# A change to a kernel

A Trainium2 kernel in raw Bass. Each change is traced through the code before it is run; then its result is given, and at the end why.

## The inputs

From the reference program:

~~~python
D_MODEL = 1024
BATCH = 1
SEQ = 512
DEPTH = 2
CHUNK = 64
N_EVEN = (DEPTH + 1) // 2
N_ODD = DEPTH // 2
EPS = 1e-6
POOL_WIDTH = D_MODEL // 2
POOL_WINDOWS = (2, 4, 8, 16)
POOL_N_GROUPS = len(POOL_WINDOWS)
POOL_GROUP = POOL_WIDTH // POOL_N_GROUPS
ATT_HEAD_DIM = 64
ATT_HEADS = (D_MODEL // 2) // ATT_HEAD_DIM
ATT_WIDTH = ATT_HEADS * ATT_HEAD_DIM
ATT_PREV_CHUNKS = 8
REL_CLIP = 256
MIX_IN = POOL_WIDTH + 3 * ATT_WIDTH
MIX_OUT = POOL_WIDTH + ATT_WIDTH
SSM_EXPAND = 2
SSM_D_INNER = SSM_EXPAND * D_MODEL
SSM_HEAD_DIM = 64
SSM_HEADS = SSM_D_INNER // SSM_HEAD_DIM
SSM_GROUPS = 8
SSM_HEADS_PER_GROUP = SSM_HEADS // SSM_GROUPS
SSM_D_STATE = 128
SSM_D_CONV = 4
SSM_CONV_DIM = SSM_D_INNER + 2 * SSM_GROUPS * SSM_D_STATE
SSM_IN = SSM_D_INNER + SSM_CONV_DIM + SSM_HEADS
DT_MIN = 0.001
DT_MAX = 0.1
MOE_GROUPS = 4
MOE_EXPERTS_PER_GROUP = 8
MOE_EXPERTS = MOE_GROUPS * MOE_EXPERTS_PER_GROUP
MOE_TOP_K = 2
MOE_D_FF = D_MODEL // 8
N_EVEN_2 = (DEPTH + 1) // 2
def setup_inputs(seed=0):
    out = dict(first_inputs(seed))
    for name, value in second_inputs(seed + 1).items():
        if name != "x":
            out[name + "_2"] = value
    return out
def setup_inputs(seed=0):
    import zlib
    import numpy as np
    out = dict(_drawn_inputs(seed))
    spreads = {}
    factors = {'pool_scale': 3.438,
     'rel_bias': 4.537,
     'ssm_conv_b': 5.634,
     'ssm_norm_w': 2.728,
     'moe_b_group': 6.864,
     'moe_b_expert': 6.677,
     'ev_q_norm_2': 8.0,
     'ev_k_norm_2': 8.0,
     'ev_v_norm_2': 3.865,
     'od_a_re_2': 64.0,
     'od_log_dt_2': 18.171,
     'od_b_re_2': 29.136,
     'od_b_im_2': 28.168,
     'od_c_re_2': 29.672,
     'od_c_im_2': 29.168,
     'ffn_conv_b_2': 3.437,
     'od_a_im_2': 6.325}
    for name, (base, spread) in spreads.items():
        noise = np.random.default_rng([zlib.crc32(name.encode()), seed]).standard_normal(out[name].shape)
        drawn = base * np.exp(spread * noise) if base else spread * noise
        out[name] = __import__('jax').numpy.asarray(drawn.astype(out[name].dtype))
    for name, factor in factors.items():
        out[name] = (out[name] * factor).astype(out[name].dtype)
    return out
~~~

## The kernel

This version passes the check below. Parts that the changes do not touch are left out, as marked.

~~~python
from contextlib import ExitStack
import concourse.bass as bass
from concourse import mybir
F32 = mybir.dt.float32
F32R = mybir.dt.float32r
I32 = mybir.dt.int32
ACT = mybir.ActivationFunctionType
ALU = mybir.AluOpType
AX = mybir.AxisListType
P = 128
SEQ = 512
D = 1024
# ... lines 13 to 19 left out
HD = 64
# ... lines 21 to 24 left out
EXPERTS = 32
# ... lines 26 to 28 left out
SLOTS = -(-(EXPERTS + (2 * SEQ - EXPERTS) // P) // 4) * 4
# ... lines 30 to 46 left out
        self.unit, self.pair, self.bank = 0, 0, 0
        self.u, self.p, self.b = {}, {}, {}
    def step(self, name, units=0, pairs=0, banks=0):
# ... lines 50 to 113 left out
    def wait(self, sem, events=1):
        entry = self._entry(sem)
        entry[0] += events
        self.e.wait_ge(sem, entry[1] + entry[0])
# ... lines 118 to 127 left out
class Loop:
    def __init__(self, engine, times, per):
        self.engine, self.times, self.per = engine, times, per
    def __enter__(self):
        self.fori = self.engine.e.Fori(0, self.times)
        i = self.fori.__enter__()
        self.saved = {}
        for sem, n in self.per.items():
            entry = self.engine._entry(sem)
            self.saved[sem.name] = (entry[0], entry[1])
# ... lines 138 to 140 left out
    def __exit__(self, *exc):
        if exc[0] is None:
            for sem, n in self.per.items():
                entry = self.engine._entry(sem)
                assert entry[0] == n, (sem.name, entry[0], n)
                done, before = self.saved[sem.name]
                entry[0], entry[1] = done + self.times * n, before
        return self.fori.__exit__(*exc)
def column_vectors(t):
    rows = [
# ... lines 151 to 166 left out
    for name, ap in rows:
        at[name] = n
        n += ap.shape[0]
    return rows, at, n
# ... lines 171 to 173 left out
def build(nc, t, out):
    plan = make_plan()
    ctx = ExitStack()
    def sem(name):
        return ctx.enter_context(nc.semaphore(name))
    def sb(name, shape, dt=F32, where=None):
        return (where or ctx).enter_context(nc.sbuf_tensor(name, shape, dt))
# ... lines 181 to 189 left out
    rows, col_at, n_cols = column_vectors(t)
# ... lines 191 to 230 left out
    XTOK = sb("XTOK", [P, NT, D], F32, r)
    ROWS = sb("ROWS", [P, n_row_tiles, P], F32, r)
    REL = sb("REL", [P, 640], F32, r)
    GAP0 = sb("GAP0", [P, 40 * 256 - HEADS * SEQ - NT * D - n_row_tiles * P - 640], F32, r)
    ADA_A = sb("ADA_A", [P, 2, 2, D], F32, r)
    ADA_SUM0 = sb("ADA_SUM0", [P, D], F32, r)
    ADA_B = sb("ADA_B", [P, 2, 2, D], F32, r)
    ADA_SUM2 = sb("ADA_SUM2", [P, D], F32, r)
    GAP1 = sb("GAP1", [P, 4 * P], F32, r)
    ADA_SUM1 = sb("ADA_SUM1", [P, D], F32, r)
# ... lines 241 to 246 left out
    S0 = sb("S0", [P, 2, TRI], F32, r)
    PT0 = sb("PT0", [P, 2, TRI], F32, r)
    U = sb("U", [P, 4, SEQ], F32, r)
    POOLED = sb("POOLED", [P, 4, SEQ], F32, r)
    PSCR = sb("PSCR", [P, 2, SEQ], F32, r)
    POOL_W = sb("POOL_W", [P, 4, P], F32, r)
    r.close()
    r = region()
# ... lines 255 to 262 stand in the diff
    GH = sb("GH", [P, 2, KD, P], F32R, r)
# ... lines 264 to 271 stand in the diff
    ROUTER_WL = sb("ROUTER_WL", [P, KD, GROUPS + EXPERTS], F32R, r)
    LOGIT = sb("LOGIT", [P, NT, GROUPS + EXPERTS], F32, r)
    GATE = sb("GATE", [P, 12, NT, EPG], F32, r)
    ESEL = sb("ESEL", [P, NT, GROUPS, EPG], F32, r)
    MASK = sb("MASK", [P, 2, NT, EXPERTS], F32, r)
    BOTH = sb("BOTH", [P, NT, EXPERTS], F32, r)
    SHARE = sb("SHARE", [P, 2, NT], F32, r)
    PLACE = sb("PLACE", [P, 3, EXPERTS], F32, r)
    POS = sb("POS", [P, 2, NT], F32, r)
    ROW_AT = sb("ROW_AT", [P, 2, NT], F32, r)
    SLOT_AT = sb("SLOT_AT", [P, SLOTS], F32, r)
    SLOT_E = sb("SLOT_E", [P, SLOTS], F32, r)
    SLOT_I = sb("SLOT_I", [P, SLOTS], I32, r)
    GATHER_I = sb("GATHER_I", [P, SLOTS], I32, r)
    SCATTER_I = sb("SCATTER_I", [P, SLOTS], I32, r)
    OWNER = sb("OWNER", [P, SLOTS, EXPERTS], F32, r)
    PLACE_AT = sb("PLACE_AT", [P, P], F32, r)
    SLOT_ROW = sb("SLOT_ROW", [P, SLOTS], F32, r)
# ... lines 290 to 338 left out
    PL = sb("PL", [P, 2, SEQ], F32R, r)
    PROJ = sb("PROJ", [P, 4, SEQ], F32, r)
    OTOK = sb("OTOK", [P, NT, D], F32, r)
# ... lines 342 to 366 left out
    BANK = [ctx.enter_context(nc.psum_tensor(f"BANK{i}", [P, SEQ], F32)) for i in range(4)]
    strip_dram = nc.dram_tensor("strip_scratch", (P, HEADS, 640), F32, kind="Internal").ap()
    rel_dram = nc.dram_tensor("rel_scratch", (HEADS, 640), F32, kind="Internal").ap()
    htok_dram = nc.dram_tensor("htok_scratch", (SEQ, D), F32, kind="Internal").ap()
    y_dram = nc.dram_tensor("y_scratch", (2 * SEQ, D), F32, kind="Internal").ap()
# ... lines 372 to 376 left out
    evac = [sem("pair_evacuated0"), sem("pair_evacuated1")]
    bank_ready = sem("bank_ready")
    bank_free = [sem(f"bank_free{i}") for i in range(4)]
# ... lines 380 to 389 left out
    def take_bank(pe, b, turns=0):
        if b // 4 + (0 if isinstance(turns, int) else 1) > 0:
            pe.e.wait_ge(bank_free[b % 4], turns + b // 4)
        return BANK[b % 4]
    def full_bank(eng, b, turns=0):
        eng.e.wait_ge(bank_ready, turns * 4 + (b + 1))
        return BANK[b % 4]
    def take_pair(pe, p, turns=0):
        if p // 2 + (0 if isinstance(turns, int) else 1) > 0:
            pe.e.wait_ge(evac[p % 2], turns + p // 2)
        return PAIR[p % 2]
    def mm3(o, wh, wl, xh, xl, start, stop):
        nc.tensor.matmul(o, wh, xh, start=start, stop=False)
        nc.tensor.matmul(o, wh, xl, start=False, stop=False)
        return nc.tensor.matmul(o, wl, xh, start=False, stop=stop)
    def unit_channels(pe, u, pair, xh, xl, tiles, first=True, last=True, off=0):
        s = u % 2
        pe.e.wait_ge(split_ready, off + (u + 1))
        for m in range(2):
            for k in range(tiles):
                c = (k * 2 + m) * P
                ins = mm3(pair[:, m, :], WH[:, s, c:c + P], WL[:, s, c:c + P], xh(k), xl(k),
                          first and k == 0, last and k == tiles - 1)
        ins.then_inc(unit_done, 1)
    def first_unit(pe, u, pair, h, off=0):
        s = u % 2
        pe.e.wait_ge(split_ready, off + (u + 1))
        for k in range(KD):
            pe.e.wait_ge(h_ready, h + k + 1)
            for m in range(2):
                c = (k * 2 + m) * P
                ins = mm3(pair[:, m, :], WH[:, s, c:c + P], WL[:, s, c:c + P], HH[:, k, :], HL[:, k, :], k == 0, k == KD - 1)
        ins.then_inc(unit_done, 1)
    def unit_tokens(pe, u, pair):
        s = u % 2
        pe.e.wait_ge(split_ready, u + 1)
        for tt in range(NT):
            o = pair[:, tt // 2, (tt % 2) * 256:(tt % 2) * 256 + 256]
            for k in range(KD):
                c, a = slice(k * 256, k * 256 + 256), slice(tt * P, tt * P + P)
                ins = mm3(o, HH[:, k, a], HL[:, k, a], WH[:, s, c], WL[:, s, c], k == 0, k == KD - 1)
# ... lines 431 to 453 left out
        for name, first, n in (("ada", 0, 2), ("ada_mixin", 2, 4), ("ada_norm1", 9, 3)):
# ... lines 455 to 495 left out
    def load_unit(sp, first, second, off=0, u=None):
# ... lines 497 to 500 left out
        if u >= 2 or not isinstance(off, int):
            sp.wait_ge(split_ready, off + (u - 1))
        for src, dst in (first, second):
            sp.dma_start(dst(RAW[:, s, :]), src).then_inc(landed[s], 16)
    def block_unit(w, c0, rows=KD, row0=0):
# ... lines 506 to 517 left out
    def sp_load_all(engine):
        sp = engine.e
        mix_in, mix_out = t["mix_w_in"][0], t["mix_w_out"][0]
        def ada(first, last):
            for n in range(first, last):
                slot, uses, before = ada_place(n)
                if before is not None:
                    sp.wait_ge(ada_used, before + 1)
                q, j = n // 4, n % 4
                src = t["ada_w"][q // 6].rearrange("(k p) n -> p k n", p=P)[:, 2 * j:2 * j + 2, (q % 6) * D:(q % 6) * D + D]
                sp.dma_start(ada_piece(slot), src).then_inc(ada_landed[slot], 16)
# ... lines 529 to 551 left out
        sp.wait_ge(rows_landed[0], 16 * row_dmas[0])
        ada(0, 2)
        sp.dma_start(XTOK[:], t["x"][0].rearrange("(t p) d -> p t d", p=P)).then_inc(x_landed, 16)
# ... lines 555 to 562 left out
        sp.wait_ge(bank_ready, plan.b["pool"] + 4)
# ... lines 564 to 655 left out
        for layer in range(2):
# ... lines 657 to 669 left out
    def act_x(act):
        b = plan.b["load"]
        for k in range(KD):
            act.e.activation(X[:, k, :], full_bank(act, b + k)[:], ACT.Copy).then_inc(bank_free[(b + k) % 4], 1)
# ... lines 674 to 706 left out
    def dve_columns_rest(dve):
        for r in range(1, n_row_tiles):
            n, b = min(P, n_cols - r * P), plan.b["columns_rest"] + r - 1
            dve.e.tensor_copy(COLS[:, r * P:r * P + n], full_bank(dve, b)[:, 0:n]).then_inc(bank_free[b % 4], 1)
    def dve_start(dve):
        b = plan.b["columns"]
        dve.e.tensor_copy(COLS[:, 0:P], full_bank(dve, b)[:, 0:P]).then_inc(bank_free[b % 4], 1)
# ... lines 714 to 729 left out
        bank = take_bank(pe, plan.b[f"norm{n}"])
# ... lines 731 to 746 left out
    def act_norm(act, n):
# ... lines 748 to 753 left out
        for k in range(KD):
            if k == 0 or pairs[k] != pairs[k - 1]:
                for p in (pairs[k] - 1, pairs[k]):
                    act.e.wait_ge(evac[p % 2], p // 2 + 1)
# ... lines 758 to 767 left out
        for k in range(KD):
            act.wait(norm_pre)
            act.e.activation(HH[:, k, :], norm_buffer(k), ACT.Copy).then_inc(norm_hi, 1)
# ... lines 771 to 775 left out
        ins = dve.e.tensor_scalar(tile, total, 1.0 / count, EPS, ALU.mult, ALU.add)
# ... lines 777 to 779 left out
    def dve_root(dve, n):
        b = plan.b[f"norm{n}"]
        bank = full_bank(dve, b)
        dve.e.tensor_scalar(RSTD[:], bank[:], 1.0 / D, EPS, ALU.mult, ALU.add).then_inc(var_ready, 1)
# ... lines 784 to 813 left out
    def dve_residual(dve, name, n, units_per_pair, gate, first=0):
        for i in range(first, n):
# ... lines 816 to 818 left out
            if gate is None:
                dve.e.tensor_tensor(X[:, c:c + 2, :], pair[:], X[:, c:c + 2, :], ALU.add).then_inc(evac[p % 2], 1)
            else:
# ... lines 822 to 824 left out
                ins.then_inc(evac[p % 2], 1)
    def pe_matrix(pe, name, n, first=0):
# ... lines 827 to 837 left out
    def act_copy_pairs(act, name, first, n, to, tokens, func=ACT.Copy):
        for i in range(n):
# ... lines 840 to 846 left out
            ins.then_inc(evac[p % 2], 1)
# ... lines 848 to 856 left out
    def dve_pool_window(dve, g):
        u, w = U[:, g, :], 2 << g
        if g % 2 == 0:
            p = plan.p["mixin"] + g // 2
            dve.e.wait_ge(evac[p % 2], p // 2 + 1)
# ... lines 862 to 876 left out
    def dve_ada_mixin(dve):
        dve_ada(dve, 8, 16)
        for q in range(4, 6):
            full_bank(dve, ada_bank(q - 2))
# ... lines 881 to 887 left out
    def dve_pool(dve):
# ... lines 889 to 891 left out
        for g in range(4):
# ... lines 893 to 895 left out
            dve.e.tensor_scalar(TMP[:, g % 2, :], full_bank(dve, b)[:], col("pool_scale", g), None, ALU.mult)\
# ... lines 897 to 901 left out
    def act_pool(act):
        for g in range(4):
            act.wait(pre_ready)
            act.e.activation(HH[:, g, :], TMP[:, g % 2, :], ACT.Copy).then_inc(hi_ready, 1)
# ... lines 906 to 908 left out
    att_sems = [{s: sem(f"att{n}_{s}") for s in ("scaled", "exp", "probs", "turned", "out")} for n in range(2)]
    def att_bank(n, h, i):
        return plan.b[f"att{n}"] + 4 * h + i
    def att_full(eng, n, h, i):
# ... lines 913 to 917 left out
        return BANK[att_bank(n, h, i) % 4]
    def out_half(n, i):
        return PAIR[(plan.p[f"att{n}"] + 1) % 2][:, i % 2, :]
    def pe_attention(pe, n, q, k, v, s, pt, fox):
# ... lines 922 to 936 left out
        def turned(h):
            bank = take_bank(pe, att_bank(n, h, 3))
            if n == 0 and h % 2 == 0 and h:
                pe_ada(pe, 5 + h // 2, bank[:, 2 * P:])
            pe.wait(w["probs"])
            pair = take_pair(pe, p0 + 2 * h)
            for i in range(3):
                o = bank if i == 2 else pair[:, i, :]
                for kt in [x for x in PT_HOME if PT_HOME[x][0] == i]:
                    for j in range(kt, NT):
                        at = PT_HOME[kt][1] + (j - kt) * P
                        ins = nc.tensor.transpose(o[:, at:at + P], s[:, h % 2, SEG[j] + kt * P:SEG[j] + kt * P + P], IDENT[:])
                ins.then_inc(w["turned"] if i < 2 else bank_ready, 1)
        def outputs(h):
            p, a = p0 + 1, (h % 2) * HD
            if h % 2 == 0:
                pe.e.wait_ge(evac[p % 2], p // 2 + max(0, h - 2))
# ... lines 954 to 963 left out
        for h in range(HEADS):
            turned(h)
# ... lines 966 to 968 left out
    def dve_attention(dve, n, s, bias):
# ... lines 970 to 991 left out
        def rest(i):
            dve.wait(hi_ready)
            dve.e.tensor_tensor(HL[:, 4 + i, :], out_half(n, i), HH[:, 4 + i, :].bitcast(F32),
                                ALU.subtract).then_inc(evac[(plan.p[f"att{n}"] + 1) % 2], 2)
# ... lines 996 to 1014 left out
    def act_attention(act, n, s, pt):
# ... lines 1016 to 1022 left out
        def high(i):
            act.wait(w["out"], 2)
            act.e.activation(HH[:, 4 + i, :], out_half(n, i), ACT.Copy).then_inc(hi_ready, 1)
        def copy(h):
            p = plan.p[f"att{n}"] + 2 * h
            for i in range(3):
                if i < 2:
                    act.wait(w["turned"])
                    o, done = PAIR[p % 2][:, i, :], evac[p % 2]
                else:
                    o, done = att_full(act, n, h, 3), bank_free[att_bank(n, h, 3) % 4]
                for kt in [x for x in PT_HOME if PT_HOME[x][0] == i]:
                    at, wide = PT_HOME[kt][1], SEQ - kt * P
                    ins = act.e.activation(pt[:, h % 2, TRI_AT[kt]:TRI_AT[kt] + wide], o[:, at:at + wide], ACT.Copy)
                if i:
                    ins.then_inc(done, 1)
        exponential(0)
        exponential(1)
        for h in range(HEADS):
            copy(h)
            if h + 2 < HEADS:
                exponential(h + 2)
            if h % 2 == 0 and h:
                high(h // 2 - 1)
        high(HEADS // 2 - 1)
# ... lines 1048 to 1055 stand in the diff
    y_landed = [sem("y_landed0"), sem("y_landed1")]
    w2_landed = [sem("w2_landed0"), sem("w2_landed1")]
    narrow_ready = sem("narrow_ready")
    IN_PLACE = OG[:, 0, :].rearrange("p (r n) -> p r n", n=P)
    IN_SLOT = OG[:, 1, 0:2 * NT * SLOTS].rearrange("p (r n) -> p r n", n=SLOTS)
    def dve_cut_narrow(dve, wh, wl, w):
        dve.link(dve.e.tensor_copy(wh, w))
        dve.e.tensor_tensor(wl, w, wh.bitcast(F32), ALU.subtract).then_inc(narrow_ready, 1)
    def pe_logits(pe, b, wh, wl, n, fresh):
        pe.wait(narrow_ready)
        bank = take_bank(pe, b)
        for k in range(KD):
            if fresh:
                pe.wait(h_ready)
            ins = mm3(bank[0:n, :], wh[:, k, :], wl[:, k, :], HH[:, k, :], HL[:, k, :], k == 0, k == KD - 1)
        ins.then_inc(bank_ready, 1)
        pe.e.wait_ge(bank_free[b % 4], b // 4 + 1)
        bank = take_bank(pe, b + 1)
# ... lines 1074 to 1076 left out
    def dve_logits(dve, b, n):
        bank = full_bank(dve, b)
        dve.e.tensor_copy(RSTD[0:n, :], bank[0:n, :]).then_inc(bank_free[b % 4], 1)
        return full_bank(dve, b + 1)[:, 0:NT * n].rearrange("p (t n) -> p t n", n=n)
# ... lines 1081 to 1084 left out
        first = GATE[:, 11, :, 0]
        dve.link(dve.e.tensor_reduce(first, scratch, AX.X, ALU.max))
        dve.link(dve.e.tensor_tensor(mark, scratch, bcast(first, 2, n), ALU.is_equal))
    def dve_router(dve, layer):
        w = moe_sems
# ... lines 1090 to 1108 left out
        dve.e.tensor_tensor(expo[:, :, GROUPS], top2, top1, ALU.subtract).then_inc(w["exp_in"], 1)
# ... lines 1110 to 1113 left out
        dve.e.tensor_tensor(BOTH[:], MASK[:, 0], MASK[:, 1], ALU.add).then_inc(w["mask"], 1)
        dve.wait(w["exp_out"])
# ... lines 1116 to 1121 left out
        bank = full_bank(dve, b)
        place, rows = (bank[:, i * NT * EXPERTS:(i + 1) * NT * EXPERTS].rearrange("p (t e) -> p t e", e=EXPERTS) for i in range(2))
        n, end, total = PLACE[:, 0, :], PLACE[:, 1, :], PLACE[:, 2, :]
        base = ESEL[:].rearrange("p t g e -> p t (g e)")
        dve.link(dve.e.tensor_reduce(total, rows.rearrange("p t e -> p e t"), AX.X, ALU.add))
# ... lines 1127 to 1132 left out
        for tt in range(1, NT):
            dve.link(dve.e.tensor_tensor(base[:, tt, :], rows[:, tt - 1, :], base[:, tt - 1, :], ALU.add))
# ... lines 1135 to 1139 left out
        dve.wait(w["consts"])
        dve.link(dve.e.tensor_tensor(IN_SLOT, bcast(SLOT_ROW[:], 1, 2 * NT), bcast(pos, 2, SLOTS), ALU.is_le))
# ... lines 1142 to 1145 left out
        dve.link(dve.e.tensor_tensor(IN_SLOT, bcast(SLOT_AT[:], 1, 2 * NT), bcast(ROW_SLOT[:], 2, SLOTS), ALU.is_equal))
        dve.e.tensor_tensor(IN_SLOT, IN_SLOT, bcast(ROW_AT[:].rearrange("p r t -> p (r t)"), 2, SLOTS), ALU.mult)\
             .then_inc(w["mapped"], 1)
        dve.link(dve.e.tensor_tensor(OWNER[:], bcast(end, 1, SLOTS), bcast(SLOT_AT[:], 2, EXPERTS), ALU.is_le))
        dve.link(dve.e.tensor_reduce(SLOT_E[:], OWNER[:], AX.X, ALU.add))
        dve.e.tensor_scalar(SLOT_I[:], SLOT_E[:], float(EXPERTS - 1), None, ALU.min).then_inc(w["experts"], 1)
        b += 1
        v = SLOT_ROW[:]
        dve.wait(w["experts"])
        dve.e.tensor_scalar(v, full_bank(dve, b)[:, 0:SLOTS], NO_ROW, None, ALU.add).then_inc(bank_free[b % 4], 1)
# ... lines 1156 to 1158 left out
        dve.e.tensor_copy(SCATTER_I[:], v).then_inc(w["index"], 1)
    def pe_router(pe, layer):
        w, b, p0 = moe_sems, plan.b[f"moe{layer}"], plan.p[f"moe{layer}"]
        pe_logits(pe, b, ROUTER_WH, ROUTER_WL, GROUPS + EXPERTS, True)
        def by_token(tt):
# ... lines 1164 to 1168 left out
            ins.then_inc(w["summed"], 1)
        by_token(0)
        by_token(1)
        pe.wait(w["mask"])
        bank = take_bank(pe, b + 2)
# ... lines 1174 to 1178 left out
        pe.wait(w["mapped"])
        bank = take_bank(pe, b + 3)
        for i in range(2 * NT):
            ins = nc.tensor.matmul(bank[:, 0:SLOTS], IN_PLACE[:, i, :], IN_SLOT[:, i, :], start=i == 0, stop=i == 2 * NT - 1)
# ... lines 1183 to 1189 left out
    def act_router(act, layer):
        w, p0 = moe_sems, plan.p[f"moe{layer}"]
        act.wait(w["exp_in"])
        expo = GATE[:, 7, :, 0:GROUPS + 1]
        act.e.activation(expo, expo, ACT.Exp).then_inc(w["exp_out"], 1)
        for tt in range(NT):
            act.wait(w["summed"])
            p = p0 + tt
            act.e.activation(HTOK[:, tt, :].rearrange("p (b n) -> p b n", b=2), PAIR[p % 2][:], ACT.Copy).then_inc(evac[p % 2], 1)
            act.e.wait_ge(evac[p % 2], p // 2 + 1)
            act.e.dma_start(htok_dram[tt * P:tt * P + P, :], HTOK[:, tt, :]).then_inc(w["saved"], 16)
    def rows_pair(layer, s):
        return plan.p[f"moe{layer}"] + NT + 2 * s
    def slot_bank(layer, s, turned):
        return plan.b[f"moe{layer}"] + 4 + 2 * s + turned
    def slot_loop(eng, first, step, per):
        first()
        step(None, 0)
        with eng.loop(SLOTS // 2 - 1, per) as e:
            for s in (1, 2):
                step(e, s)
        step(None, SLOTS - 1)
        step(None, SLOTS)
    def stage(e, s, behind=0):
        return e is not None or 0 <= s - behind < SLOTS
    def pe_moe(pe, layer):
        w, u0 = moe_sems, plan.u[f"moe{layer}"]
        rows_of = lambda s: XG[:, s % 2, :].rearrange("p (c k) -> p c k", k=KD)
        def rows(e, s):
            pe.wait(gathered[s % 2], 16)
            pair = take_pair(pe, rows_pair(layer, s), turns(e, 2))
            for k in range(KD):
                ins = nc.tensor.transpose(pair[:, k // 4, (k % 4) * P:(k % 4) * P + P], rows_of(s)[:, :, k], IDENT[:])
            ins.then_inc(w["rows"], 1)
        def up(e, s):
            p, u, bank = rows_pair(layer, s), u0 + s, take_bank(pe, slot_bank(layer, s, 0), turns(e, 1))
            pe.e.wait_ge(evac[p % 2], turns(e, 2) + (p // 2 + 1))
            pe.e.wait_ge(split_ready, turns(e, 2) + (u + 1))
            for k in range(KD):
                wh, wl = (a[:, u % 2].rearrange("p (m k n) -> p k m n", m=2, k=KD)[:, k] for a in (WH, WL))
                ins = mm3(bank[:, 0:256].rearrange("p (m n) -> p m n", m=2), GH[:, s % 2, k, :], GL[:, s % 2, k, :], wh, wl,
                          k == 0, k == KD - 1)
            ins.then_inc(unit_done, 1)
        def turn(e, s):
            b = slot_bank(layer, s, 0)
            pe.e.wait_ge(bank_free[b % 4], turns(e, 1) + (b // 4 + 1))
            bank = take_bank(pe, b + 1, turns(e, 1))
            nc.tensor.transpose(bank[:, 0:P], HID[:, s % 2, :], IDENT[:]).then_inc(bank_ready, 2)
        def down(e, s):
# ... lines 1239 to 1248 stand in the diff
                rows(e, s + 1)
            if stage(e, s, 1):
                turn(e, s - 1)
            if stage(e, s):
# ... lines 1253 to 1259 stand in the diff
            pair = take_pair(pe, rows_pair(layer, SLOTS) + i)
            for m in range(2):
                for tt in range(NT):
                    c = (2 * i + m) * P
                    ins = nc.tensor.transpose(pair[:, m, tt * P:tt * P + P], HTOK[:, tt, c:c + P], IDENT[:])
            ins.then_inc(w["y_turned"], 1)
    def act_moe(act, layer):
        w, u0 = moe_sems, plan.u[f"moe{layer}"]
        def rows(e, s):
            act.wait(w["rows"])
# ... lines 1270 to 1277 stand in the diff
            act.e.wait_ge(unit_done, turns(e, 2) + (u - 1))
            act.e.activation(WH[:, u % 2], RAW[:, u % 2], ACT.Copy).then_inc(split_hi, 1)
        def hidden(e, s):
            bank = BANK[slot_bank(layer, s, 0) % 4]
            act.e.wait_ge(unit_done, turns(e, 2) + (u0 + s + 1))
            act.e.activation(HS[:, s % 2, :], bank[:, 0:P], ACT.Silu).then_inc(w["silu"], 1)
        def output(e, s):
            p = rows_pair(layer, s) + 1
            act.wait(w["down"])
            if e is not None or s >= 2:
                act.e.wait_ge(scattered[s % 2], turns(e, 16) + 16 * (SLOTS // 2 * layer + s // 2))
            act.e.activation(OG[:, s % 2, :].rearrange("p (b n) -> p b n", b=2), PAIR[p % 2][:], ACT.Copy).then_inc(evac[p % 2], 1)
        def first():
            weights(None, 0)
            rows(None, 0)
        def step(e, s):
            if stage(e, s, -1):
                rows(e, s + 1)
            if stage(e, s, 1):
                turned(e, s - 1)
            if stage(e, s, -1):
                weights(e, s + 1)
            if stage(e, s):
                hidden(e, s)
            if stage(e, s, 1):
                output(e, s - 1)
        slot_loop(act, first, step, {w["rows"]: 2, w["down"]: 2})
        for c in range(2):
            act.e.wait_ge(scattered[c], 16 * (SLOTS // 2) * (layer + 1))
        for tt in range(NT):
            to = (XG, OG)[tt % 2]
            if tt >= 2:
                act.e.wait_ge(w["combined"], 4 * layer + tt - 1)
            for r in range(2):
                row = r * SEQ + tt * P
                act.e.dma_start(to[:, r, :], y_dram[row:row + P, :]).then_inc(y_landed[tt % 2], 16)
    def dve_moe(dve, layer):
        w, u0 = moe_sems, plan.u[f"moe{layer}"]
        def rows(e, s):
            p = rows_pair(layer, s)
# ... lines 1318 to 1328 stand in the diff
            dve.e.tensor_tensor(WL[:, u % 2], RAW[:, u % 2], WH[:, u % 2].bitcast(F32), ALU.subtract).then_inc(split_ready, 1)
        def hidden(e, s):
# ... lines 1331 to 1353 stand in the diff
            dve.link(dve.e.tensor_scalar(HTOK[:, tt, :], src[:, 0, :], SHARE[:, 0, tt:tt + 1], None, ALU.mult))
            dve.e.scalar_tensor_tensor(HTOK[:, tt, :], src[:, 1, :], SHARE[:, 1, tt:tt + 1], HTOK[:, tt, :], ALU.mult, ALU.add)\
                 .then_inc(w["combined"], 1)
        for i in range(4):
            p = rows_pair(layer, SLOTS) + i
            dve.wait(w["y_turned"])
            for m in range(2):
                c = 2 * i + m
                ins = dve.e.scalar_tensor_tensor(X[:, c, :], PAIR[p % 2][:, m, :], mod(layer, 5, c), X[:, c, :], ALU.mult, ALU.add)
            ins.then_inc(evac[p % 2], 1)
    def pool_moe(pool, layer):
        w = moe_sems
        pool.e.memset(XG[:], 0.0)
        pool.e.iota(SLOT_AT[:], [[1, SLOTS]], base=0, channel_multiplier=0, allow_small_or_imprecise_dtypes=True)
        pool.e.iota(ROW_AT[:], [[SEQ, 2], [P, NT]], base=-int(NO_ROW), channel_multiplier=1, allow_small_or_imprecise_dtypes=True)
        pool.e.iota(PLACE_AT[:], [[1, P]], base=0, channel_multiplier=0, allow_small_or_imprecise_dtypes=True)
        pool.e.iota(SLOT_ROW[:], [[P, SLOTS]], base=0, channel_multiplier=0, allow_small_or_imprecise_dtypes=True)\
            .then_inc(w["consts"], 1)
        pool.wait(w["consts"])
        pool.wait(w["index"])
        pool.wait(w["saved"], 16 * NT)
        def gather(s):
            if s >= 2:
                p = rows_pair(layer, s - 2)
                pool.e.wait_ge(evac[p % 2], p // 2 + 1)
            pool.e.indirect_dma_start(XG[:, s % 2, :], None, htok_dram, bass.IndirectOffsetOnAxis(ap=GATHER_I[:, s:s + 1], axis=0),
                                      bounds_check=SEQ - 1, oob_is_err=False).then_inc(gathered[s % 2], 16)
        def scatter(s):
            p = rows_pair(layer, s) + 1
# ... lines 1383 to 1394 stand in the diff
            if s + 2 < SLOTS:
# ... lines 1396 to 1402 stand in the diff
        w, sp, u0 = moe_sems, engine.e, plan.u[f"moe{layer}"]
        engine.wait(w["experts"])
        def two_slots(i, first):
            for c in range(2):
                expert = sp.value_load(SLOT_I[0:1, at(i, first + c)], min_val=0, max_val=EXPERTS - 1)
                w1, w3, w2 = (t[n][layer][bass.ds(expert, 1)].rearrange("e d f -> (e d) f") for n in ("moe_w1", "moe_w3", "moe_w2"))
# ... lines 1409 to 1415 stand in the diff
            two_slots(i * 2, 2)
        sp_unit[0] += SLOTS
        for c in range(2):
            engine.wait(y_landed[c], 2 * 32)
    ssm_sems = {s: sem(f"ssm_{s}") for s in ("exp_in", "exp_out", "log_ready", "cum_ready", "cum_saved", "conv_in", "conv_ready",
                                             "decay_in", "decay_out", "masked", "first_head", "gated")}
    row_landed = [sem("decay_row_landed0"), sem("decay_row_landed1")]
    SERIES = [1 / 13, 1 / 11, 1 / 9, 1 / 7, 1 / 5, 1 / 3]
# ... lines 1424 to 1427 left out
    def dve_softplus(dve, x, o, s, exp_in, exp_out, sign):
        dve.link(dve.e.tensor_scalar(s[0], x, -1.0, None, ALU.mult))
        dve.e.tensor_tensor(s[0], s[0], x, ALU.max).then_inc(exp_in, 1)
        dve.wait(exp_out)
# ... lines 1432 to 1441 left out
    def act_softplus(act, y, exp_in, exp_out):
        act.wait(exp_in)
        act.e.activation(y, y, ACT.Exp, scale=-1.0).then_inc(exp_out, 1)
# ... lines 1445 to 1449 left out
        bank = take_bank(pe, b + 1)
# ... lines 1451 to 1454 left out
        bank = take_bank(pe, b + 2)
# ... lines 1456 to 1459 left out
    def act_dt(act):
        w = ssm_sems
        act.wait(w["exp_in"])
        act.e.activation(DTS[:, 0], DTS[:, 0], ACT.Exp, scale=-1.0)
        act.e.activation(DT_ROW[:, 1, :], DT_ROW[:, 1, :], ACT.Exp).then_inc(w["exp_out"], 1)
# ... lines 1465 to 1472 left out
    def dve_dt(dve):
# ... lines 1474 to 1480 left out
        dve_softplus(dve, DTS[:, 5], DT[:], [DTS[:, i] for i in range(4)], w["exp_in"], w["exp_out"], 1)
# ... lines 1482 to 1484 left out
        dve.e.tensor_copy(ACS[:, 0, :], full_bank(dve, b)[0:SSM_H, :]).then_inc(bank_free[b % 4], 1)
# ... lines 1486 to 1489 left out
        dve.link(dve.e.tensor_copy(ACS_COL[:].rearrange("p t h -> p (t h)"), full_bank(dve, b)[:, 0:NT * SSM_H]))
        dve.e.tensor_copy(RSTD[0:1, 0:1], ONES[0:1, 0:1]).then_inc(bank_free[b % 4], 1)
    def pe_ssm_unit(pe, e, c, j):
        pair = take_pair(pe, plan.p["ssm"] + 3 * c + j, turns(e, 3))
        unit_channels(pe, plan.u["ssm"] + 3 * c + j, pair, hh, hl, KD, off=times(e, 6))
    def turns(e, n):
        return 0 if e is None else e * n
    times = turns
    def conv_tiles(c, j):
        return (2, (16 + c, 24 + c), 2) if j == 0 else (0, (2 * c, 2 * c + 1), 4)
    def act_ssm_conv(act, e, c, j):
        w, par = ssm_sems, c % 2
        first, tiles, step = conv_tiles(c, j)
        p = plan.p["ssm"] + 3 * c + j
        pair = full_pair(act, plan.u["ssm"] + 3 * c + j, p, times(e, 6))
# ... lines 1505 to 1509 left out
        act.e.wait_ge(evac[p % 2], turns(e, 3) + (p // 2 + 1))
        both = CONV[:, par, first:first + 2, :]
        act.e.activation(both, both, ACT.Silu).then_inc(w["conv_ready"], 1)
    def act_ssm_gate(act, e, c):
        u, p = plan.u["ssm"] + 3 * c + 2, plan.p["ssm"] + 3 * c + 2
        pair = full_pair(act, u, p, times(e, 6))
        act.e.activation(ZS[:, c % 2], pair[:], ACT.Silu).then_inc(evac[p % 2], 1)
    def dve_ssm_conv(dve, e, c, j):
        w, par = ssm_sems, c % 2
        first, tiles, step = conv_tiles(c, j)
        p = plan.p["ssm"] + 3 * c + j
        pair = PAIR[p % 2]
# ... lines 1522 to 1529 left out
        ins.then_inc(evac[p % 2], 1)
# ... lines 1531 to 1537 left out
    def pe_ssm_scores(pe, e, c):
        par = c % 2
        pe.wait(ssm_sems["conv_ready"], 2)
        for m in range(2):
            bank = take_bank(pe, ssm_scores_bank(c, m), turns(e, 4))
# ... lines 1543 to 1545 left out
        for j in (2, 3, 4):
            bank = take_bank(pe, ssm_scores_bank(c, j), turns(e, 4))
# ... lines 1548 to 1552 left out
    def pe_ssm_heads(pe, e, c, m):
        w = ssm_sems
        bank = take_bank(pe, ssm_heads_bank(c, m), turns(e, 4))
# ... lines 1556 to 1565 left out
    def pe_ssm_norm(pe, e, c):
        pe.wait(sq_ready)
        bank = take_bank(pe, ssm_norm_bank(c), turns(e, 4))
# ... lines 1569 to 1583 left out
    def dve_ssm_scores(dve, e, c):
        for m in range(2):
            b = ssm_scores_bank(c, m)
            bank = full_bank(dve, b, turns(e, 4))
# ... lines 1588 to 1616 left out
    def dve_ssm_output(dve, e, c):
# ... lines 1618 to 1623 left out
        dve.e.wait_ge(bank_free[b % 4], turns(e, 4) + (b // 4 + 1))
        dve.e.tensor_tensor(G[:, at(times(e, 4), 2 * c, 2), :], TMP[:], ZS[:, par], ALU.mult).then_inc(w["gated"], 1)
    def dve_ssm_variance(dve, e, c):
        bank = full_bank(dve, ssm_norm_bank(c), turns(e, 4))
        dve.e.tensor_scalar(RSTD[:], bank[:], 1.0 / 256, EPS, ALU.mult, ALU.add).then_inc(var_ready, 1)
    def dve_ssm_norm(dve, e, c):
# ... lines 1630 to 1632 left out
        dve.e.wait_ge(bank_free[b % 4], turns(e, 4) + (b // 4 + 1))
# ... lines 1634 to 1706 left out
    def act_ssm_out(act):
        for half in range(2):
# ... lines 1709 to 1711 left out
            for k in range(KD):
                act.e.activation(HH[:, k, :], G[:, half * KD + k, :], ACT.Copy).then_inc(hi_ready, 1)
    g_ready = sem("g_ready")
    def dve_ssm_out(dve):
        dve.e.tensor_copy(RSTD[:, 0:1], ONES[:, 0:1]).then_inc(g_ready, 1)
        for half in range(2):
# ... lines 1718 to 1722 left out
            for i in range(4):
# ... lines 1724 to 1728 left out
                ins.then_inc(evac[p % 2], 1)
# ... lines 1730 to 1735 left out
    gate_sems = {s: sem(f"gate_{s}") for s in ("exp_in", "exp_out", "log_ready", "cum_ready")}
    gmlp_landed, half_ready, qk_ready, spatial_ready = (sem(s) for s in ("gmlp_landed", "half_ready", "qk_ready", "spatial_ready"))
    def evin_copied(eng, first):
        for p in (plan.p["evin"] + first, plan.p["evin"] + first + 1):
            eng.e.wait_ge(evac[p % 2], p // 2 + 1)
# ... lines 1741 to 1770 left out
    def act_evin(act):
# ... lines 1772 to 1775 left out
        act_softplus(act, FGL[:, 0], gate_sems["exp_in"], gate_sems["exp_out"])
# ... lines 1777 to 1791 left out
    def dve_evin(dve):
# ... lines 1793 to 1806 left out
        dve.e.tensor_copy(FCUM[:, 0, :], full_bank(dve, b)[0:HEADS, :]).then_inc(bank_free[b % 4], 1)
# ... lines 1808 to 1824 left out
    def act_gmlp(act):
        for g in range(4):
            act.wait(pre_ready)
            act.e.activation(HH[:, g, :], VSQ[:, g, :], ACT.Copy).then_inc(hi_ready, 1)
# ... lines 1829 to 1872 left out
    ffn_sems = {s: sem(f"ffn_{s}") for s in ("conv_in", "gate", "hidden", "hidden_hi", "hidden_ready")}
# ... lines 1874 to 1888 left out
    def act_ffn(act, layer):
        w, u0, p0 = ffn_sems, plan.u[f"ffn{layer}"], plan.p[f"ffn{layer}"]
        with act.loop(FB // 2, {w["hidden"]: 2}) as i:
            for b in range(2):
# ... lines 1893 to 1898 left out
                act.e.wait_ge(evac[b], i + ((p0 + b) // 2 + 1))
# ... lines 1900 to 1902 left out
                act.e.activation(FHH[:, bass.ds(i * 2 + b, 1), :], TMP[:, b:b + 1, :], ACT.Copy).then_inc(w["hidden_hi"], 1)
    def dve_ffn(dve, layer):
        w, u0, p0 = ffn_sems, plan.u[f"ffn{layer}"], plan.p[f"ffn{layer}"]
        with dve.loop(FB // 2, {w["conv_in"]: 4, w["gate"]: 2, w["hidden"]: 2, w["hidden_hi"]: 2, dve.chain: 2}) as i:
            for b in range(2):
# ... lines 1908 to 1916 left out
                ins.then_inc(evac[b], 1)
# ... lines 1918 to 1920 left out
                dve.wait(w["hidden_hi"])
# ... lines 1922 to 1924 left out
        with dve.e.Fori(0, 2) as i:
            for c in range(2):
                pair = full_pair(dve, u0 + FB + 3 * c + 2, p0 + FB + c, i * 6)
                x = X[:, bass.ds(i * 4 + 2 * c, 2), :]
                dve.e.tensor_tensor(x, pair[:], x, ALU.add).then_inc(evac[c], 1)
    ple_landed, ple_hi, ple_gate = sem("ple_landed"), sem("ple_hi"), sem("ple_gate")
    def act_ple_load(act, layer):
        for s in range(2):
            act.e.wait_ge(evac[s], plan.p[f"ple{layer}"] // 2)
# ... lines 1934 to 1963 left out
    def act_ple_rows(act, layer):
        for k in range(2):
            act.e.activation(PH[:, k, :], full_bank(act, plan.b[f"ple_rows{layer}"] + k)[:], ACT.Copy).then_inc(ple_hi, 1)
    def act_ple(act, layer):
        u0, p0 = plan.u[f"ple{layer}"], plan.p[f"ple{layer}"]
        for half in range(2):
            u, p = u0 + 3 * half, p0 + 4 * half
            for i in range(4):
                pair = full_pair(act, u + max(i - 1, 0), p + i)
                if half and i == 0 or i == 3:
                    act.e.wait_ge(evac[(p + i - 1) % 2], (p + i - 1) // 2 + 1)
                if i < 2:
                    act.e.activation(PROJ[:, 2 * i:2 * i + 2, :], pair[:], ACT.Copy).then_inc(evac[(p + i) % 2], 1)
# ... lines 1977 to 1984 left out
    def dve_ple_gates(dve, layer):
        p0 = plan.p[f"ple{layer}"]
        for half in range(2):
            for i in range(2):
# ... lines 1989 to 1991 left out
                dve.e.tensor_tensor(X[:, c:c + 2, :], TMP[:], X[:, c:c + 2, :], ALU.add).then_inc(evac[p % 2], 1)
# ... lines 1993 to 2000 left out
    def dve_glu(dve):
        for i in range(KD):
# ... lines 2003 to 2005 left out
            dve.e.tensor_tensor(X[:, i, :], TMP[:, i % 2, :], X[:, i, :], ALU.add).then_inc(evac[p % 2], 1)
    s5_sems = {s: sem(f"s5_{s}") for s in ("a_landed", "landed", "vec_in", "vec_out", "consts", "bb", "angles", "tab", "w1x",
# ... lines 2008 to 2018 left out
        bank = take_bank(pe, b)
# ... lines 2020 to 2045 left out
        bank = full_bank(dve, b)
# ... lines 2047 to 2139 left out
    def pool_s5_consts(pool):
        w = s5_sems
        pool.e.wait_ge(s5_sems["landed"], 96)
        for s in range(2):
            pool.e.wait_ge(evac[s], plan.p["s5"] // 2)
# ... lines 2145 to 2152 left out
        pool.e.memset(CAX[:], 0.0).then_inc(w["consts"], 1)
        pool.wait(w["consts"])
# ... lines 2155 to 2159 left out
    def pool_s5_step(pool, k):
# ... lines 2161 to 2169 left out
        for part, op in ((0, ALU.subtract), (1, ALU.add)):
            for h in range(2):
                rows = slice(h * HD, h * HD + HD)
# ... lines 2173 to 2203 left out
        bank = take_bank(pe, s5_a(k, 2), t2(e, 3))
# ... lines 2205 to 2209 left out
        bank = take_bank(pe, s5_a(k, 3), t2(e, 3))
# ... lines 2211 to 2215 left out
        pair = take_pair(pe, plan.p["s5"] + k, t2(e, 1))
# ... lines 2217 to 2225 left out
        bank = take_bank(pe, s5_y(k), t2(e, 3))
# ... lines 2227 to 2232 left out
        bank = take_bank(pe, s5_out(k), t2(e, 3))
# ... lines 2234 to 2258 left out
    def act_s5_prepare(act, e, k):
# ... lines 2260 to 2262 left out
        for part in range(2):
            b = s5_a(k, part)
            bank = full_bank(act, b, t2(e, 3))
            act.e.activation(W1_T[:, par, part].rearrange("p t n -> p (t n)"), bank[:], ACT.Copy).then_inc(bank_free[b % 4], 1)
# ... lines 2267 to 2272 left out
        act.e.activation(U4[:, par].rearrange("p t n -> p (t n)"), full_bank(act, b, t2(e, 3))[:], ACT.Copy).then_inc(bank_free[b % 4], 1)
    def act_s5_output(act, e, k):
# ... lines 2275 to 2277 left out
        act.e.activation(Y4[:].rearrange("p t n -> p (t n)"), full_bank(act, b, t2(e, 3))[:], ACT.Copy).then_inc(bank_free[b % 4], 1)
    def act_s5_gelu(act, e, k):
# ... lines 2280 to 2284 left out
        act.e.activation(HH[:, step_at(e, k), :], SQ[:, par:par + 1, :], ACT.Copy).then_inc(hi_ready, 1)
    def act_s5(act):
        w, b = s5_sems, plan.b["s5c"]
        for m in range(4):
            bank = full_bank(act, b + m)[:].rearrange("p (t h c) -> p t h c", h=2, c=S5_C)
            for h in range(2):
                rows = slice(h * HD, h * HD + HD)
# ... lines 2292 to 2295 left out
        act.wait(w["consts"])
# ... lines 2297 to 2303 left out
    def dve_s5_start(dve):
        w = s5_sems
        dve.e.wait_ge(w["landed"], 96)
        dve.wait(w["consts"])
# ... lines 2308 to 2315 left out
        index = bcast(S5_AT[:], 1, S5_TILES)
# ... lines 2317 to 2329 left out
    def dve_s5_prepare(dve, e, k):
# ... lines 2331 to 2340 left out
        for h in range(2):
            rows = slice(h * HD, h * HD + HD)
# ... lines 2343 to 2346 left out
    def dve_s5_states(dve, e, k):
        w, par, p = s5_sems, k % 2, plan.p["s5"] + k
        pair = PAIR[p % 2]
# ... lines 2350 to 2356 left out
        ins.then_inc(evac[p % 2], 1)
        dve.e.wait_ge(evac[p % 2], t2(e, 1) + (p // 2 + 1))
# ... lines 2359 to 2376 left out
        bank = full_bank(dve, b, t2(e, 3))
# ... lines 2378 to 2402 left out
    def sp_store(sp):
        for b in range(plan.b["store"] + KD - 4, plan.b["store"] + KD):
            sp.wait_ge(bank_free[b % 4], b // 4 + 1)
        sp.dma_start(out[0].rearrange("(t p) d -> p t d", p=P), OTOK[:]).then_inc(out_saved, 16)
        sp.wait_ge(out_saved, 16)
# ... lines 2408 to 2585 left out
    with ctx:
# ... lines 2587 to 2593 left out
        def _(eng):
            sp = Engine(eng, sp_chain)
# ... lines 2596 to 2619 left out
~~~

## The check

Each version is built for the chip and then run in the instruction-level simulator with its race detector on. The run must end, and the outputs must be finite and agree with the reference within bounds. A version can fail by a data race, a semaphore race, a deadlock, NaN or inf, wrong values, a read of memory that it has not written, or a refusal by the build. The simulator fills memory that was never written with NaN and refuses most reads of bytes that still belong to an earlier tile. The race detector takes semaphore waits and drains, with what follows from them, as order. Queue order serves between TensorE's matmuls and transposes, except in the row-tile case below; on another engine it does not order a compute instruction's write after an earlier compute instruction's read, whatever the distance. It also counts as data races, when nothing orders them, two engines on one PSUM bank and 32-partition quadrant, reads included; two matmuls from different row tiles of one tiling mode into one bank and quadrant; and two Pool instructions in which different Q7 cores both read or both write the same 16 partitions, the cores being counted from each operand's start partition. A wait on an engine's compute instruction covers its earlier compute instructions. Most reads of SBUF or PSUM bytes last written under another tensor's name are refused, padding included.

## Change 1, to the kernel above

~~~diff
--- before.py
+++ after.py
@@ -255,8 +255,7 @@
     r2 = region()
     HTOK = sb("HTOK", [P, NT, D], F32, r2)
     r2.close()
-    W2H = sb("W2H", [P, 2, D], F32R, r)
-    W2L = sb("W2L", [P, 2, D], F32R, r)
+    ADA_ROOM = sb("ADA_ROOM", [P, 4, D], F32, r)
     W2RAW = sb("W2RAW", [P, 2, D], F32, r)
     XG = sb("XG", [P, 2, D], F32, r)
     OG = sb("OG", [P, 2, D], F32, r)
@@ -264,8 +263,7 @@
     GL = sb("GL", [P, 2, KD, P], F32R, r)
     HS = sb("HS", [P, 2, P], F32, r)
     HID = sb("HID", [P, 2, P], F32, r)
-    HTH = sb("HTH", [P, 2, P], F32R, r)
-    HTL = sb("HTL", [P, 2, P], F32R, r)
+    HT = sb("HT", [P, 4, P], F32, r)
     IDENT_R = sb("IDENT_R", [P, P], F32R, r)
     STRICT = sb("STRICT", [P, P], F32, r)
     ROUTER_WH = sb("ROUTER_WH", [P, KD, GROUPS + EXPERTS], F32R, r)
@@ -1048,8 +1046,8 @@
     def pe_after_h(pe, pairs):
         for s in range(2):
             pe.e.wait_ge(evac[s], pairs // 2)
-    moe_sems = {s: sem(f"moe_{s}") for s in ("exp_in", "exp_out", "consts", "mask", "experts", "mapped", "index", "saved", "rows_hi", "silu", "hidden_hi", "w2_hi",
-                                             "w2_ready", "summed", "rows", "down", "combined",
+    moe_sems = {s: sem(f"moe_{s}") for s in ("exp_in", "exp_out", "consts", "mask", "experts", "mapped", "index", "saved", "rows_hi", "silu",
+                                             "summed", "rows", "down", "combined",
                                              "y_turned")}
     gathered = [sem("gathered0"), sem("gathered1")]
     scattered = [sem("scattered0"), sem("scattered1")]
@@ -1239,10 +1237,10 @@
             b, p = slot_bank(layer, s, 1), rows_pair(layer, s) + 1
             pair = take_pair(pe, p, turns(e, 2))
             pe.e.wait_ge(bank_free[b % 4], turns(e, 1) + (b // 4 + 1))
-            pe.wait(w["w2_ready"])
+            pe.wait(w2_landed[s % 2], 16)
             for m in range(2):
                 c = slice(m * SEQ, m * SEQ + SEQ)
-                ins = mm3(pair[:, m, :], HTH[:, s % 2, :], HTL[:, s % 2, :], W2H[:, s % 2, c], W2L[:, s % 2, c], True, True)
+                ins = nc.tensor.matmul(pair[:, m, :], HT[:, s % 2, :], W2RAW[:, s % 2, c], start=True, stop=True)
             ins.then_inc(w["down"], 1)
         def step(e, s):
             if stage(e, s, -1):
@@ -1253,7 +1251,7 @@
                 up(e, s)
             if stage(e, s, 1):
                 down(e, s - 1)
-        slot_loop(pe, lambda: rows(None, 0), step, {gathered[0]: 16, gathered[1]: 16, w["w2_ready"]: 2})
+        slot_loop(pe, lambda: rows(None, 0), step, {gathered[0]: 16, gathered[1]: 16, w2_landed[0]: 16, w2_landed[1]: 16})
         for tt in range(NT):
             pe.wait(w["combined"])
         for i in range(4):
@@ -1270,8 +1268,9 @@
             act.e.activation(GH[:, s % 2].rearrange("p (b k) n -> p b (k n)", b=2), PAIR[rows_pair(layer, s) % 2][:], ACT.Copy)\
                  .then_inc(w["rows_hi"], 1)
         def turned(e, s):
-            bank = full_bank(act, slot_bank(layer, s, 1), turns(e, 1))
-            act.e.activation(HTH[:, s % 2, :], bank[:, 0:P], ACT.Copy).then_inc(w["hidden_hi"], 1)
+            b = slot_bank(layer, s, 1)
+            bank = full_bank(act, b, turns(e, 1))
+            act.e.activation(HT[:, s % 2, :], bank[:, 0:P], ACT.Copy).then_inc(bank_free[b % 4], 1)
         def weights(e, s):
             u = u0 + s
             act.e.wait_ge(landed[u % 2], turns(e, 32) + 32 * (u // 2 + 1))
@@ -1318,11 +1317,6 @@
             dve.wait(w["rows_hi"])
             dve.e.tensor_tensor(GL[:, s % 2].rearrange("p (b k) n -> p b (k n)", b=2), PAIR[p % 2][:],
                                 GH[:, s % 2].rearrange("p (b k) n -> p b (k n)", b=2).bitcast(F32), ALU.subtract).then_inc(evac[p % 2], 1)
-        def turned(e, s):
-            b = slot_bank(layer, s, 1)
-            dve.wait(w["hidden_hi"])
-            dve.e.tensor_tensor(HTL[:, s % 2, :], BANK[b % 4][:, 0:P], HTH[:, s % 2, :].bitcast(F32), ALU.subtract)\
-                 .then_inc(bank_free[b % 4], 1)
         def weights(e, s):
             u = u0 + s
             dve.e.wait_ge(split_hi, turns(e, 2) + (u + 1))
@@ -1331,23 +1325,16 @@
             b = slot_bank(layer, s, 0)
             dve.wait(w["silu"])
             dve.e.tensor_tensor(HID[:, s % 2, :], HS[:, s % 2, :], BANK[b % 4][:, P:2 * P], ALU.mult).then_inc(bank_free[b % 4], 1)
-        def down_weights(e, s):
-            dve.wait(w["w2_hi"])
-            dve.e.tensor_tensor(W2L[:, s % 2], W2RAW[:, s % 2], W2H[:, s % 2].bitcast(F32), ALU.subtract).then_inc(w["w2_ready"], 1)
         def first():
             weights(None, 0)
             rows(None, 0)
         def step(e, s):
             if stage(e, s, -1):
                 rows(e, s + 1)
-            if stage(e, s, 1):
-                turned(e, s - 1)
-            if stage(e, s, -1):
                 weights(e, s + 1)
             if stage(e, s):
                 hidden(e, s)
-                down_weights(e, s)
-        slot_loop(dve, first, step, {w["rows_hi"]: 2, w["hidden_hi"]: 2, w["silu"]: 2, w["w2_hi"]: 2})
+        slot_loop(dve, first, step, {w["rows_hi"]: 2, w["silu"]: 2})
         for tt in range(NT):
             src = (XG, OG)[tt % 2]
             dve.wait(y_landed[tt % 2], 32)
@@ -1383,12 +1370,6 @@
             pool.e.wait_ge(evac[p % 2], p // 2 + 1)
             pool.e.indirect_dma_start(y_dram, bass.IndirectOffsetOnAxis(ap=SCATTER_I[:, s:s + 1], axis=0), OG[:, s % 2, :], None,
                                       bounds_check=2 * SEQ - 1, oob_is_err=False).then_inc(scattered[s % 2], 16)
-        def weights(s):
-            if s >= 2:
-                p = rows_pair(layer, s - 2) + 1
-                pool.e.wait_ge(evac[p % 2], p // 2 + 1)
-            pool.e.wait_ge(w2_landed[s % 2], 16 * (SLOTS // 2 * layer + s // 2 + 1))
-            pool.e.tensor_scalar(W2H[:, s % 2], W2RAW[:, s % 2], 1.0, 1.0, ALU.mult, ALU.mult).then_inc(w["w2_hi"], 1)
         gather(0)
         gather(1)
         for s in range(SLOTS):
@@ -1396,7 +1377,6 @@
                 gather(s + 2)
             if s >= 2:
                 scatter(s - 2)
-            weights(s)
         scatter(SLOTS - 2)
         scatter(SLOTS - 1)
     def sp_moe(engine, layer):
@@ -1409,7 +1389,7 @@
                 part = lambda m, wm: (wm.rearrange("(p k) n -> p (k n)", k=KD), lambda raw: raw[:, m * D:m * D + D])
                 load_unit(sp, part(0, w1), part(1, w3), off=i, u=u0 + first + c)
                 if layer or first:
-                    sp.wait_ge(w["w2_ready"], i + (SLOTS * layer + first + c - 1))
+                    sp.wait_ge(w["down"], i + (SLOTS * layer + first + c - 1))
                 sp.dma_start(W2RAW[:, c, :], w2).then_inc(w2_landed[c], 16)
         two_slots(0, 0)
         with sp.Fori(0, SLOTS // 2 - 1) as i:
~~~

### Trace

1. Hunks in order.
 - Region: `W2H`, `W2L` ([P,2,D] each) become `ADA_ROOM` [P,4,D]; `HTH`, `HTL` ([P,2,P] each) become `HT` [P,4,P] F32.
 - `moe_sems`: `hidden_hi`, `w2_hi`, `w2_ready` go.
 - `pe_moe.down`: waits on `w2_landed[s % 2]` by 16; two plain matmuls on `HT`, `W2RAW` replace six split ones. The PE loop table gets both `w2_landed` at 16.
 - `act_moe.turned`: writes `HT` and increments `bank_free[b % 4]`.
 - `dve_moe`: `turned` and `down_weights` go; `weights(s+1)` directly follows `rows(s+1)`.
 - `pool_moe`: `weights` goes.
 - `sp_moe`: the refill of `W2RAW` waits on `w["down"]`.

2. Space. 2·D+2·D words equal 4·D, and 2·P+2·P equal 4·P. So `W2RAW`, `XG`, `OG` and everything after `HT` keep their addresses. `ADA_ROOM` is never accessed in the printed lines, and `HT` rows 2 and 3 are never read. `HT[:, s % 2]` is written by ACT under that name before PE reads it. No unwritten byte is read.

3. Operand legality. Stationary is `HT[:, s % 2, :]`, [128 ff, 128 tokens]; moving is `W2RAW[:, s % 2, c]`, [128 ff, 512]; both F32 in SBUF. Output `pair[:, m, :]` is 512 fp32 columns. The Trainium skill's tensor-engine page allows 128×512 moving for every dtype, and one bank holds 512 fp32. Each half has `start=True, stop=True`, and contraction is 128 = MOE_D_FF, so one matmul is the complete sum. Previously the `mm3` call used start and stop around three products of the same value; the plain fp32 product gives that value without dropping a term. The product is `hidden.T.T @ w2`, as before.

4. Does the PE count on `w2_landed` agree? SLOTS: 32 + 992//128 = 39, rounded up to 40. `step(None, 0)` performs no `down`. The loop runs 19 times with s = 1, 2, so `down(0)` and `down(1)` wait 16 on each semaphore: the table matches. Trip 0 waits for 16, trip 9 for 160, trip 18 for 304; `step(39)` does `down(38)`, giving 320 on semaphore 0, and `step(40)` does `down(39)`, 320 on semaphore 1. SP makes 20 loads per slot per layer, 320. Layer 1 continues from 320. The setup of `Loop.__enter__` is partly left out, but `gathered` uses the same table with 16.

5. Can two loads be in flight on one `w2_landed`? The load for slot s+2 waits on `down` of slot s. In `two_slots(i*2, 2)` the value is 2i + 40·layer + 2 + c − 1, that is 2i+c+1 in layer 0. The previous user of `W2RAW[:, c]` is slot 2i+c, and its `down` brings the count to 2i+c+1. For i = 0, c = 0 the value is 1; at i = 18, c = 1 it is 38, after slot 37, for slot 39. In layer 1 with first = 0 the values are 39 and 40, the last two of layer 0. The increment sits on the last matmul of the slot, so both reads are done. So PE has already passed its wait for the earlier landing, and no race remains.

6. Does that longer wait deadlock SP? SP at slot s issues `load_unit(s)` first, then stops for `down(s-2)`, delaying unit s+1. `down(s-2)` is in PE's step s−1, after `rows(s)`, `turn(s-2)` and `up(s-1)`. `up(s-1)` needs split unit s−1, whose load was issued earlier. ACT's step s−1 goes `rows(s)`, `turned(s-2)`, `weights(s)`, and unit s is already issued. DVE's step s−1 goes `rows(s)`, `weights(s)`, `hidden(s-1)`, which again needs only unit s. Nothing before `down(s-2)` needs unit s+1. First trip: SP at slot 2 waits for `down(0)` in PE step 1, needing units 0 and 1, unit 2 at most for DVE's step 1; all are issued. The cycle does not exist.

7. Pool without `weights`. At trip s it issues `gather(s+2)` (after evacuation of rows s) and `scatter(s-2)` (after output s−2). Output s−2 is in ACT step s−1, which needs gather s, issued at trip s−2. No circular wait. The waits lost with `weights` were on `w2_landed` and on the outputs' evacuation two slots back; scatter repeats the latter for each slot.

8. Is `HT` protected? Read after write: `down` keeps `pe.e.wait_ge(bank_free[b % 4], turns(e, 1) + (b // 4 + 1))` with b = `slot_bank(layer, s, 1)`, now incremented by ACT's copy that writes `HT`. Exactly one increment per bank use remains, since DVE's was removed with its function. Write after read: `turned(s)` overwrites what `down(s-2)` read. `full_bank` waits for `turn(s)`, issued in PE step s+1 after `down(s-2)` in step s−1, and a wait on a compute instruction covers its engine's earlier compute instructions. Order holds.

9. PSUM: the bank of `turn(s)` is read by ACT only; PE reuses it through `take_bank` after `bank_free`. DVE no longer reads it. `pair` of `down` is taken after the `evac` of `output(s-1)`. No conflict.

10. Did the removed DVE waits order anything else? `GL[(s+1)%2]` was read by `up(s-1)`; `rows_hi` follows PE `rows(s+1)`, issued after `up(s-1)`. `WL` follows `split_hi`, which ACT gives after `unit_done` of unit u−2. `HID[s%2]` was read by `turn(s-2)`; `silu` follows `up(s)`, later on PE. `HS[s%2]`: `up(s)` waits for the `bank_free` of `hidden(s-2)`. All close without `hidden_hi` or `w2_hi`. The DVE loop table, `rows_hi` 2 and `silu` 2, matches the two steps of one trip.

11. After the layer, PE is the last reader of `W2RAW` and `HT`. ACT's outputs wait on `down`, then come scatters, `y_landed` and `combined`; SP ends with `engine.wait(y_landed[c], 2 * 32)`. Later writers in left-out lines cannot be checked one by one, but those that follow this chain are ordered.

12. Weighing. No fault was found. The riskiest new access is PE's direct read of `W2RAW` against SP's refill, closed by `sp.wait_ge(w["down"], i + (SLOTS * layer + first + c - 1))`, with the landing side closed by `pe.wait(w2_landed[s % 2], 16)`. Residual doubt lies in left-out lines. The forecast is that the version passes.

Verdict before the run: it passes the check (chance of passing: 90 in 100).

### Result

The version passed the check. It also gave the right result on a Trainium2 chip.

## Why change 1 passed

A near version failed with a data race:

~~~text
RaceCondition: Single-core race (core 0)
WRITE(PLACE_AT) without proper synchronization with prior op READ(ADA_SUM0) which is PE instruction #964, but this WRITE is only synchronized with PE instructions through #946.
Prior Instruction I-5236 :  PE Matmult out=[dt.float32@BANK0_set+1:[[512, 128], [1, 1]]] in=[dt.float32@ONES_set:[[128, 128], [1, 1]], dt.float32@ADA_SUM0_set+128:[[1024, 128], [1, 128]]] start_tensor_calc=True stop_tensor_calc=True tile_size=(128, 128) tile_position=(0, 0) 
Current Instruction I-2808 :  PL Iota out=[dt.float32@PLACE_AT_set:[[128, 128], [1, 128]]] pattern=[[1, 128]] base=0 channel_multiplier=0 
~~~

From that version to this one:

~~~diff
--- before.py
+++ after.py
@@ -256,4 +256,5 @@
     HTOK = sb("HTOK", [P, NT, D], F32, r2)
     r2.close()
+    ADA_ROOM = sb("ADA_ROOM", [P, 4, D], F32, r)
     W2RAW = sb("W2RAW", [P, 2, D], F32, r)
     XG = sb("XG", [P, 2, D], F32, r)
@@ -263,5 +264,5 @@
     HS = sb("HS", [P, 2, P], F32, r)
     HID = sb("HID", [P, 2, P], F32, r)
-    HT = sb("HT", [P, 2, P], F32, r)
+    HT = sb("HT", [P, 4, P], F32, r)
     IDENT_R = sb("IDENT_R", [P, P], F32R, r)
     STRICT = sb("STRICT", [P, P], F32, r)
~~~

The place most likely to break was the layout, not the arithmetic. The region holding `PLACE_AT` reuses bytes of the closed region that held `ADA_SUM0`. `pool_moe` issues the memset and the iotas, including `pool.e.iota(PLACE_AT[:]`, before its first printed wait, `pool.wait(w["consts"])`. So where `PLACE_AT` lies decides which old readers the write must be ordered after.

The passing version fills the freed bytes: `ADA_ROOM` has 4·D words for `W2H` and `W2L`, and `HT` with [P, 4, P] has the 4·P of `HTH` and `HTL`. Everything behind keeps its address.

The near version lacks `ADA_ROOM` and has `HT` as [P, 2, P]. `PLACE_AT` moves down by 4096 + 256 = 4352 words, 17,408 bytes per partition. The message then names the pair: the Pool iota into `PLACE_AT`, synchronized with PE only through #946, against PE #964, a matmul reading `ADA_SUM0`.

The deciding rule is the message's: a write needs semaphore order after another engine's read of the same bytes. Exact addresses stand in left-out lines. Either padding alone: not run.

The trace in hindsight. The forecast was right. Step 2 decided it: "2·D+2·D words equal 4·D, and 2·P+2·P equal 4·P", so "everything after `HT` keep their addresses". It used that fact only for space and unwritten reads, and never asked which older tensor lies beneath. Step 12 therefore named the `W2RAW` refill as riskiest, while the near version broke on `PLACE_AT` over `ADA_SUM0`.

The counts recompute: 40 slots, 19 trips, waits of 16, 160, 304 and 320, and 38, 39 and 40 on `down`.

Step 4 leans on left-out lines of `Loop.__enter__`, and step 11 on unprinted later writers. The passing run settles both for the simulator; the chip run gave the right result.

To carry over. When a change removes or shrinks buffers in a region that reuses an earlier region's bytes, check where each later buffer lands, and whether its first write, above all one issued before any wait, is ordered after the old tensor's last reader.
